# A change to a kernel

A Trainium2 kernel in raw Bass. Each change is traced through the code before it is run; then its result is given, and at the end why.

## The inputs

From the reference program:

~~~python
D_MODEL = 1024
BATCH = 1
SEQ = 256
DEPTH = 2
N_GROUPS = 4
MIX_HEADS = 4
HEAD_DIM = D_MODEL // (N_GROUPS * MIX_HEADS)
GROUP_WIDTH = MIX_HEADS * HEAD_DIM
MIX_WIDTH = N_GROUPS * GROUP_WIDTH
Q_BLOCK = 128
MLSTM_CHUNK = 64
MLSTM_CONV = 4
NSA_CMP_BLOCK = 32
NSA_CMP_STRIDE = 16
NSA_SEL_BLOCK = 64
NSA_N_SEL = 16
NSA_WINDOW = 512
NUM_BUCKETS = 32
MAX_DISTANCE = 128
D_FF = 2816
N_EXPERTS = 8
TOP_K = 2
D_FF_EXPERT = 3584
MOE_ROW_BLOCK = 128
NORM_EPS = 1e-6
MASK_VALUE = 1e30
N_DENSE = (DEPTH + 1) // 2
N_MOE = DEPTH // 2
IN_WIDTHS = (2 * GROUP_WIDTH, GROUP_WIDTH, GROUP_WIDTH, 2 * MIX_HEADS,
             GROUP_WIDTH, GROUP_WIDTH, GROUP_WIDTH, MIX_HEADS,
             GROUP_WIDTH, GROUP_WIDTH, GROUP_WIDTH,
             GROUP_WIDTH, 6 * HEAD_DIM, 3 * MIX_HEADS)
IN_WIDTH = sum(IN_WIDTHS)
kernel_name = "hybrid_parallel_heads_mlstm_fox_sb_nsa_moe"
~~~

The reference program's inputs, by name, type and shape:

~~~text
x: float32 [1, 256, 1024]
c: float32 [1, 1024]
rel_bias: float32 [32, 4]
ada_w: float32 [2, 1024, 6144]
ada_b: float32 [2, 6144]
norm1_g: float32 [2, 1024]
norm2_g: float32 [2, 1024]
w_in: float32 [2, 1024, 3224]
w_out: float32 [2, 1024, 1024]
mlstm_conv_w: float32 [2, 4, 512]
mlstm_gate_b: float32 [2, 8]
mlstm_out_g: float32 [2, 256]
fox_f_b: float32 [2, 4]
fox_q_g: float32 [2, 64]
fox_k_g: float32 [2, 64]
nsa_q_g: float32 [2, 64]
nsa_k_g: float32 [2, 3, 64]
nsa_cmp_pos: float32 [2, 32, 64]
nsa_cmp_wk: float32 [2, 2048, 64]
nsa_cmp_wv: float32 [2, 2048, 64]
nsa_gate_b: float32 [2, 12]
ffn_wg: float32 [1, 1024, 2816]
ffn_wu: float32 [1, 1024, 2816]
ffn_wd: float32 [1, 2816, 1024]
moe_router_w: float32 [1, 1024, 8]
moe_router_b: float32 [1, 8]
moe_wg: float32 [1, 8, 1024, 3584]
moe_wu: float32 [1, 8, 1024, 3584]
moe_wd: float32 [1, 8, 3584, 1024]
~~~

## The kernel

This version passes the check below. Parts that the changes do not touch are left out, as marked.

~~~python
from contextlib import ExitStack
import concourse.bass as bass
from concourse import mybir
F32 = mybir.dt.float32
U32 = mybir.dt.uint32
ALU = mybir.AluOpType
ACT = mybir.ActivationFunctionType
AX = mybir.AxisListType
D = 1024
KC = D // 128
TT = 2
S = 256
DEPTH = 2
H = 4
# ... lines 15 to 17 left out
N_EXP = 8
# ... lines 19 to 21 left out
RING = 7
LOADS = 21
BLK = 128
OVER = 3
# ... lines 26 to 33 left out
CONST_W = _at
# ... lines 35 to 86 left out
assert sorted(i for k, i in PE_ORDER if k == "third") == list(range(NH)) and sum(k == "finish" for k, _ in DVE_ORDER) == 5
# ... lines 88 to 99 left out
FIRST_EXPERT = len(SEQ)
assert FIRST_EXPERT % RING == 0 and LOADS % RING == 0
class Step:
    def __init__(self, w, tile, y, loads, rounds, first, last, begin, end):
        self.w, self.tile, self.y, self.loads, self.rounds = w, tile, y, loads, rounds
        self.first, self.last, self.begin, self.end = first, last, begin, end
# ... lines 106 to 108 left out
def expert_steps(tile, rounds):
    return [Step(w, tile, 0, [3 * u + p for p in range(3)], rounds, True, True, u == 0, u == 6)
            for u, (_, w) in enumerate(FE_UNITS)]
class Ordered:
    def __init__(self, eng, own):
        self.eng, self.own, self.n, self.base = eng, own, {}, {}
    def __call__(self, ins, sem=None):
        sem = self.own if sem is None else sem
        key = id(sem)
        self.n[key] = self.n.get(key, 0) + 1
        ins.then_inc(sem, 1)
        self.eng.wait_ge(sem, self.n[key] + self.base.get(key, 0))
    def also(self, sem):
        self.n[id(sem)] = self.n.get(id(sem), 0) + 1
        self.eng.sem_inc(sem, 1)
def program(nc, t, out):
    ctx = ExitStack()
    with ctx:
        def sb(name, shape, dt=F32):
            return ctx.enter_context(nc.sbuf_tensor(name, shape, dt))
        def sem(name):
            return ctx.enter_context(nc.semaphore(name))
# ... lines 131 to 136 left out
        const = sb("const", [128, CONST_W])
# ... lines 138 to 140 left out
        table = sb("table", [32, H])
        onehot, future = (hT[0:p, 2 * k:2 * k + 2, :].rearrange("p a n -> p (a n)") for k, p in enumerate((32, H)))
        negm = sb("neg_m_run", [H, S])
        ccol = sb("c_col", [128, KC])
# ... lines 145 to 147 left out
        scaleA = sb("mod_scale", [128, 2, KC])
        gate = sb("gate_rows", [128, 2, D])
# ... lines 150 to 156 stand in the diff
        rs = sb("rstd", [128, 32])
        prob = sb("prob", [128, 2, 384])
# ... lines 159 to 166 left out
        reverse = pf[:, 384:512]
# ... lines 168 to 201 left out
        rw = sb("router_w", [128, KC, N_EXP])
# ... lines 203 to 209 left out
        lg, top8, topf, tw = listed(TT, N_EXP), listed(TT, 8), listed(TT, 8), listed(TT, 4)
        wts = listed(TT, N_EXP + 1)
        picked = listed(TT, N_EXP)
        rank = listed(TT, N_EXP + 1)
        wtmp = listed(40)
        overi = sb("overflow_experts", [1, 8], mybir.dt.int32)
        pick = [acc[:, 0, 256 * q:256 * q + 256].rearrange("p (t n) -> p t n", t=TT) for q in range(2)]
        pickT = [acc[:, 1, 256 * q:256 * q + 256].rearrange("p (t n) -> p t n", t=TT) for q in range(2)]
        ysb = fT[:, :, :].rearrange("p a n -> p (a n)")
        scratch = nc.dram_tensor("rel_scratch", [H, 512], F32)
        ps = [ctx.enter_context(nc.psum_tensor(f"bank{i}", [128, 512], F32)) for i in range(8)]
        def cst(name, p=128):
            a, w = CONST[name]
            return const[0:p, a:a + w]
        def prm(l, name, p0=0, p1=128):
            a, w = PAR[name]
            return par[p0:p1, l, a:a + w]
# ... lines 227 to 232 stand in the diff
        bias_ready = sem("bias_ready")
        gate_w_in = sem("gate_w_in")
# ... lines 235 to 240 left out
        vec_seq = sem("vec_seq")
        act_seq = sem("act_seq")
# ... lines 243 to 305 left out
        wout_done = sem("wout_done")
        x_mixed = sem("x_mixed")
# ... lines 308 to 314 stand in the diff
        over_ready = sem("over_ready")
        x_final = sem("x_final")
# ... lines 317 to 321 left out
        def loaded(eng, n, base=0):
            eng.wait_ge(ring_full[slot_of(n)], base * 16 + 16 * (n // RING + 1))
        def slot_view(i, w):
            return ring[:, slot_of(i), 0:KC * w].rearrange("p (k n) -> p k n", k=KC)
        def slot_down(i, w):
            return ring[:, slot_of(i), 0:(w // 128) * D].rearrange("p (f n) -> p f n", n=D)
# ... lines 328 to 342 stand in the diff
                sp.dma_start(dst, src).then_inc(ring_full[slot_of(n)], 16)
            def swiglu_load(n, m, c0, w, j, base=0):
                if j < 2:
                    put(n, slot_view(n, w), m[:, c0:c0 + w].rearrange("(k p) n -> p k n", p=128), base)
                else:
                    put(n, slot_down(n, w), m[c0:c0 + w, :].rearrange("(f p) n -> p f n", p=128), base)
            def gate_weights(l):
                sp.dma_start(wgate[:, :, :], t["w_gates"][l].rearrange("(k p) n -> p k n", p=128)).then_inc(gate_w_in, 16)
            def side_loads(l):
                sp.dma_start(gate[:, 0, :], t["ada_b"][l:l + 1, 2 * D:3 * D].to_broadcast([128, D])).then_inc(layer_in, 16)
# ... lines 353 to 360 stand in the diff
                    sp.wait_ge(x_mixed, TT)
                    gate_weights(1)
# ... lines 363 to 370 left out
            sp.dma_start(rw[:, :, :], t["moe_router_w"][0].rearrange("(k p) n -> p k n", p=128)).then_inc(router_in, 16)
            experts = [t[n].rearrange("a e r c -> (a e r) c") for n in ("moe_wg", "moe_wu", "moe_wd")]
            def expert_loads(e, base):
                for u, (c0, w) in enumerate(FE_UNITS):
                    for j, rows in enumerate((D, D, D_FE)):
                        swiglu_load(3 * u + j, experts[j][bass.ds(e * rows, rows), :], c0, w, j, base)
            first = FIRST_EXPERT // RING
            with sp.Fori(0, N_EXP) as e:
# ... lines 379 to 390 stand in the diff
        def _(pool):
            do = Ordered(pool, pool_seq)
            for a in (vpad[:, :, :], vblk[:, :, :], pc[:, :, :, :]):
                do(nc.gpsimd.memset(a, 0.0))
            do(nc.gpsimd.memset(mv[:, :, :, DH:DH + 1], 1.0))
# ... lines 396 to 402 stand in the diff
                return act.activation(rs[0:p, 0:cols], small[0:p, 32:32 + cols], ACT.Exp, scale=-0.5)
# ... lines 404 to 410 stand in the diff
                if n == 0:
                    act.wait_ge(rel_ready, 1)
                    act.dma_start(scratch.ap(), relrow[:, :]).then_inc(rel_saved, 16)
                    act.dma_start(gate[:, 1, :], t["ada_b"][0:1, 5 * D:6 * D].to_broadcast([128, D])).then_inc(gate2_in, 16)
                if n == 2:
                    act.dma_start(gate[:, 1, :], t["ada_b"][1:2, 5 * D:6 * D].to_broadcast([128, D])).then_inc(gate2_in, 16)
# ... lines 417 to 421 left out
            def mixer(l):
                for n, (c, g) in enumerate(GROUPS):
# ... lines 424 to 426 left out
                    if c is None:
                        do(act.activation(graw[:, :], b[0:36, 0:S], ACT.Copy))
                        do(act.activation(ng[:, :, 0:12], b[:, 256:288].rearrange("p (a n) -> p a n", a=2)[:, :, 0:12], ACT.Copy), proj_evac)
                    elif c == 0:
                        do(act.activation(qkraw[:, 2 * g:2 * g + 2, 3:3 + S], halves, ACT.Copy), proj_evac)
                    elif c == 1:
                        do(act.activation(mv[:, g, :, 0:DH], b[:, 0:256].rearrange("p (h d) -> p h d", h=H), ACT.Copy))
                        do(act.activation(mo[:, g, :], b[:, 256:512], ACT.Copy), proj_evac)
                    elif c == 2:
                        do(act.activation(fqk[:, g, :, :], b[:, :].rearrange("p (h d) -> p h d", h=8), ACT.Copy), proj_evac)
                    elif c == 3:
                        do(act.activation(fv[:, g, :], b[:, 0:256], ACT.Copy), proj_evac)
                    elif c == 4:
                        do(act.activation(sT[:, 2 * g:2 * g + 2, :], halves, ACT.Copy, scale=1.0 if g else DH ** -0.5), proj_evac)
                    elif c == 5:
                        do(act.activation(sv[:, g, :], b[:, 0:256], ACT.Copy))
                        do(act.activation(nqk[:, g, 0:4, :], b[:, 256:512].rearrange("p (h d) -> p h d", h=H), ACT.Copy), proj_evac)
                    elif g == 0:
                        do(act.activation(kvT[:, :], b[:, 0:S], ACT.Copy), proj_evac)
                    else:
                        kv = b[:, 0:256].rearrange("p (a b d) -> p a b d", a=2, b=2)
                        do(act.activation(nqk[:, g - 1, 4:6, :], kv[:, :, 0, :], ACT.Copy))
                        do(act.activation(nqk[:, g - 1, 6, :], kv[:, 0, 0, :], ACT.Copy))
                        do(act.activation(nv[:, g - 1, :, :], kv[:, :, 1, :], ACT.Copy), proj_evac)
# ... lines 451 to 499 left out
                for k in ACT_CHUNKS:
                    act.wait_ge(mixT_done, KC * l + (k | 1) + 1)
                    do(act.activation(hT[:, k, :], ps[k // 2][:, 256 * (k % 2):256 * (k % 2) + 256], ACT.Copy,
                                      scale=prm(l, "out_g")[:, k:k + 1]), mixT_act)
            def swiglu(f, steps, base, do, after=lambda j: None):
                for j in range(len(steps) + 1):
                    if j < len(steps):
                        st = steps[j]
                        act.wait_ge(f["g"], base + j + 1)
                        if st.last:
                            act.sem_inc(ring_free[slot_of(st.loads[0])], 1)
                        if j:
                            act.wait_ge(f["h"], base + j)
                        do(act.activation(hsig[:, 0:st.w], ps[4][:, 0:st.w], ACT.Tanh, scale=0.5), f["tanh"])
                    if j:
                        w = steps[j - 1].w
                        act.wait_ge(f["T"], base + j)
                        if j >= 3:
                            act.wait_ge(f["d"], base + j - 2)
                        do(act.activation(hbT[:, (j - 1) % 2, 0:w], ps[6][:, 0:w], ACT.Copy), f["T_evac"])
                    after(j)
            def gathered_in(f, tile, count, do):
                act.wait_ge(f["gathered"], count)
# ... lines 523 to 531 stand in the diff
                act.wait_ge(rel_saved, 16)
                sc = scratch.ap()
                for h in range(H):
                    for col, w, at in ((0, 128, 128), (128, 256, 0)):
                        src = bass.AP(sc.tensor, h * 512 + at, [[1, 128], [1, w]])
                        act.dma_start(bias[:, h, col:col + w], src).then_inc(bias_in, 16)
            act.wait_ge(vec_seq, 1)
# ... lines 539 to 541 left out
            swiglu(ffn, dense_steps(), 0, do)
            norm(1, 0)
            mixer(1)
            norm(1, 1)
# ... lines 546 to 575 stand in the diff
            def transpose_norm(n):
                pe.wait_ge(xn_ready, n + 1)
# ... lines 578 to 582 left out
            def ada_reduce(l, c):
                pe.wait_ge(acc_ready, 12 * l + c + 1)
                if l:
                    pe.wait_ge(mod_evac, 12 * l + c)
                elif c >= 2:
                    pe.wait_ge(mod_evac, c - 1)
                b = ps[7] if l else ps[6 + c % 2]
                if c in (4, 5, 10, 11):
                    last = mm(b[:, :], ones_all, acc[:, c % 2, :], start=True, stop=True)
                else:
                    for q in range(4):
                        last = mm(b[:, q:q + 1], acc[:, c % 2, 128 * q:128 * q + 128], ones, start=True, stop=True)
# ... lines 595 to 601 stand in the diff
                pe.wait_ge(gate_w_in, 16 * (l + 1))
                for n, (c, g) in enumerate(GROUPS):
# ... lines 604 to 633 left out
                    if g == (2 if c == 6 else 1):
                        pe.wait_ge(proj_done, NG * l + n + 1)
                        pe.sem_inc(ring_free[slot_of(i)], 1)
# ... lines 637 to 641 left out
                                                           ident[0:w_, 0:w_])
                        last.then_inc(gate_T, 1)
# ... lines 644 to 655 stand in the diff
                            for q in range(2):
                                for tt in range(TT):
# ... lines 658 to 662 left out
                def first(i):
# ... lines 664 to 682 left out
                    else:
                        r = slice(DH * (h % 2), DH * (h % 2) + DH)
# ... lines 685 to 796 left out
                for half in range(2):
# ... lines 798 to 804 left out
                    pe.wait_ge(wout_done, 4 * l + 2 * half + 2)
                    pe.sem_inc(ring_free[slot_of(i)], 1)
            def swiglu(f, steps, base, before_up=lambda j: None, before_down=lambda j: None, after=lambda j: None):
                def up(j, part):
# ... lines 809 to 812 left out
                    if j:
                        pe.wait_ge(f["h"], base + j)
# ... lines 815 to 818 left out
                def turn(j):
                    pe.wait_ge(f["h"], base + j + 1)
# ... lines 821 to 823 left out
                def down(j):
                    st = steps[j]
                    nf = st.w // 128
                    if st.first:
                        loaded(pe, st.loads[2], st.rounds)
                    pe.wait_ge(f["T_evac"], base + j + 1)
                    for half in range(2):
                        for q in range(nf):
                            last = mm(ps[st.y + half][:, :], hbT[:, j % 2, 128 * q:128 * q + 128],
                                      slot_down(st.loads[2], st.w)[:, q, 512 * half:512 * half + 512],
                                      start=st.begin and q == 0, stop=st.end and q == nf - 1)
                    last.then_inc(f["d"], 1)
                def free_down(j):
                    if steps[j].last:
                        pe.wait_ge(f["d"], base + j + 1)
                        pe.sem_inc(ring_free[slot_of(steps[j].loads[2])], 1)
# ... lines 840 to 854 left out
            def gather(f, q, count, added=None):
                pe.wait_ge(f["onehot"], count)
                for tt in range(TT):
                    last = nc.tensor.transpose(ps[7][:, 128 * tt:128 * tt + 128], pick[q][:, tt, :], ident)
                last.then_inc(f["turned"], 1)
                if added is not None:
                    pe.wait_ge(f["added"], added)
                for k in range(KC):
                    for tt in range(TT):
                        last = mm(ps[2 + k // 4][:, 128 * (k % 4):128 * (k % 4) + 128], xn[:, tt, 128 * k:128 * k + 128],
# ... lines 865 to 878 stand in the diff
            transpose_norm(1)
            pe.wait_ge(hT_act, 8)
            pe.wait_ge(hT_vec, 8)
            swiglu(ffn, dense_steps(), 0, after=lambda j: ada_reduce(1, j - 2) if 2 <= j < 12 else None)
# ... lines 883 to 901 left out
            gather(moe, 0, 1)
            first = FIRST_EXPERT // RING
            with pe.Fori(0, N_EXP // 2) as i:
                def before_up(j):
                    if j in (0, 7):
                        pe.wait_ge(moe["in_act"], i * 2 + (j // 7 + 1))
# ... lines 908 to 915 stand in the diff
                        return
                    if u == 1:
                        scatter(moe, 1 - q, 0, i * 2 + (q + 1), i * 2 + (q + 1))
                    if u == 2:
                        scatter(moe, 1 - q, 1, i * 2 + (q + 1), i * 2 + (q + 1), i * 4 + (2 * q + 1))
                    if u == 3:
                        gather(moe, 1 - q, i * 2 + (q + 2), i * 4 + (2 * q + 2))
                swiglu(moe, expert_steps(0, i * 6 + first) + expert_steps(1, i * 6 + (first + 3)), i * 14, before_up, before_down, after)
            for half in range(2):
# ... lines 925 to 945 stand in the diff
            do(TS(cond[:, :], cond[:, :], 1.0, None, ALU.add))
            do(V.reciprocal(cond[:, :], cond[:, :]))
            do(TTop(cond[:, :], cond[:, :], ccol[:, :], ALU.mult))
            def ada_sum(l, c):
                i = AT[(l, "ada", c)]
                loaded(dve, i)
                if 12 * l + c >= 2:
                    dve.wait_ge(acc_reduced, 12 * l + c - 1)
                w, a = slot_view(i, 512), acc[:, c % 2, :]
                do(TS(a, w[:, 0, :], cond[:, 0:1], None, ALU.mult))
                for k in range(1, KC):
                    ins = STT(a, w[:, k, :], cond[:, k:k + 1], a, ALU.mult, ALU.add)
                    do(ins, acc_ready if k == KC - 1 else None)
                dve.sem_inc(ring_free[slot_of(i)], 1)
            def ada_take(l, c):
                dve.wait_ge(acc_reduced, 12 * l + c + 1)
                b = ps[7] if l else ps[6 + c % 2]
                if c in (4, 5, 10, 11):
                    if c == 4:
                        dve.wait_ge(layer_in, 48 * (l + 1))
                    if c == 10:
                        dve.wait_ge(gate2_in, 16 * (l + 1))
                    g = gate[:, c // 6, 512 * (c % 2):512 * (c % 2) + 512]
                    do(TTop(g, b[:, :], g, ALU.add), mod_evac)
                else:
                    do(TTop(modc[:, 4 * c:4 * c + 4], b[:, 0:4], prm(l, "ada_b")[:, 4 * c:4 * c + 4], ALU.add), mod_evac)
            def mod_scale(l, which):
                sc = modc[:, 24 * which + 8:24 * which + 16]
                do(STT(scaleA[:, which, :], sc, 1.0, prm(l, "norm2" if which else "norm1"), ALU.add, ALU.mult), mod_ready)
# ... lines 975 to 986 left out
            def sumsq(src, dst, n):
                for a in range(0, n, 8):
                    m = min(8, n - a)
                    sq = wide[0:src.shape[0], 0:m * DH].rearrange("p (a d) -> p a d", d=DH)
                    do(TTop(sq, src[:, a:a + m, :], src[:, a:a + m, :], ALU.mult))
                    last = V.tensor_reduce(dst[:, a:a + m], sq, AX.X, ALU.add)
                    if a + m < n:
                        do(last)
# ... lines 995 to 1012 stand in the diff
                do(TS(gz[:, :], graw[0:8, :], gb[0:8, :], None, ALU.add))
                do(TS(ig0[:, :], graw[32:36, :], gb[32:36, :], None, ALU.add))
                nb = prm(l, "nsa_gate_b").rearrange("p (o n) -> p o n", o=1).to_broadcast([128, TT, 12])
                do(TTop(ng[:, :, 0:12], ng[:, :, 0:12], nb, ALU.add))
                do(STT(gl[:, :], gz[:, :], -1.0, gz[:, :], ALU.mult, ALU.max), gate_abs)
                dve.wait_ge(gate_ln, l + 1)
                do(STT(gz[:, :], gz[:, :], 0.0, gl[:, :], ALU.min, ALU.subtract))
# ... lines 1020 to 1022 left out
                do(TTop(ucap, cumf[0:H, :], ig0, ALU.subtract))
                do(V.tensor_tensor_scan(negm[:, :], ucap, ucap, 0.0, ALU.min, ALU.min))
                do(TTop(ucap, ig0, cumf[0:H, :], ALU.subtract))
                do(TTop(nmrow, negm[:, :], cumf[0:H, :], ALU.subtract), gate_rows)
# ... lines 1027 to 1030 left out
                for q in range(4):
                    o = conv[:, q, :]
                    do(TS(o, qkraw[:, q, 3:3 + S], cw[:, 4 * q:4 * q + 1], None, ALU.mult))
                    for j in range(1, 4):
                        ins = STT(o, qkraw[:, q, 3 - j:3 - j + S], cw[:, 4 * q + j:4 * q + j + 1], o, ALU.mult, ALU.add)
# ... lines 1036 to 1040 left out
                if l == 0:
                    dve.wait_ge(bias_turned, 1)
                    for h in range(H):
# ... lines 1044 to 1049 stand in the diff
                ada_sum0(7)
                dve.wait_ge(proj_evac, NG * l + 7)
# ... lines 1052 to 1058 left out
                do(TTop(fall, fall, bc(rs[:, 0:16], DH), ALU.mult), fox_norm)
# ... lines 1060 to 1075 left out
                for n in range(NCMP):
                    last = TTop(cmpx[:, :, n], kvT[:, 16 * n:16 * n + 32], prm(l, "cmp_pos"), ALU.add)
# ... lines 1078 to 1081 left out
                def part1(i):
                    kind, h = HEADS[i]
                    e = probs[i % 4]
                    if kind == "stick":
                        b = ps[i % 4][:, 0:384]
                        dve.wait_ge(stick_sp, N_STICK * l + h + 1)
                        do(STT(e, b, 0.0, e, ALU.max, ALU.add))
                        do(STT(e, cst("strict_T"), 0.0, e, ALU.is_ge, ALU.mult), stick_masked)
# ... lines 1090 to 1093 left out
                    if kind == "mlstm":
                        m = ps[2 + i % 2]
                        mask = cst("causal_T")
                        do(TTop(e[:, 0:256], m[:, 0:256], mask[:, 0:256], ALU.add))
                        do(TTop(e[:, 256:384], m[:, 128:256], mask[:, 256:384], ALU.add), head_shift)
# ... lines 1099 to 1121 left out
                def finish(gi):
# ... lines 1123 to 1126 left out
                    dst = [mix[:, tt, cols:cols + 256].rearrange("p (h d) -> p h d", h=H) for tt in range(TT)]
# ... lines 1128 to 1204 left out
                def cmp_weights(_):
# ... lines 1206 to 1210 left out
                    do(TTop(s3, s3, g0, ALU.mult))
                    do(TTop(pcv, pcv, bc(small[:, 16:24], NCMP), ALU.mult))
                    for tt in range(TT):
                        valid = cst("valid_cmp")[:, NCMP * tt:NCMP * tt + NCMP].rearrange("p (o n) -> p o n", o=1).to_broadcast([128, H, NCMP])
                        do(TTop(pc[:, tt, :, 0:NCMP], pc[:, tt, :, 0:NCMP], valid, ALU.mult), cmp_probs if tt else None)
# ... lines 1216 to 1228 left out
                for half in range(2):
                    for tt in range(TT):
                        dve.wait_ge(wout_done, 4 * l + 2 * half + tt + 1)
                        xs = x[:, tt, 512 * half:512 * half + 512]
                        do(TTop(wide[:, 0:512], ps[4 + 2 * half + tt][:, :], gate[:, 0, 512 * half:512 * half + 512], ALU.mult))
                        do(TTop(xs, xs, wide[:, 0:512], ALU.add), x_mixed if half == 1 else None)
            def swiglu(f, steps, base, do, between=lambda j: None):
                for j, st in enumerate(steps):
                    sg, hb = hsig[:, 0:st.w], hbuf[:, j % 2, 0:st.w]
                    dve.wait_ge(f["tanh"], base + j + 1)
                    if j >= 2:
                        dve.wait_ge(f["T"], base + j - 1)
                    do(STT(hb, sg, 1.0, ps[4][:, 0:st.w], ALU.add, ALU.mult))
                    dve.wait_ge(f["u"], base + j + 1)
                    if st.last:
                        dve.sem_inc(ring_free[slot_of(st.loads[1])], 1)
                    do(STT(hb, hb, 0.5, ps[5][:, 0:st.w], ALU.mult, ALU.mult), f["h"])
                    between(j)
            def onehot_of(f, q, e, do, shift=0.0):
                for tt in range(TT):
                    r = rank[:, tt, bass.ds(e, 1)]
                    if shift:
                        do(TS(wtmp[:, tt:tt + 1], r, -shift, None, ALU.add))
                        r = wtmp[:, tt:tt + 1]
                    do(TS(pick[q][:, tt, :], cst("iota"), r, None, ALU.is_equal), f["onehot"] if tt else None)
            def gathered_in(f, q, count, do):
                dve.wait_ge(f["turned"], count)
                do(V.tensor_copy(pickT[q], ps[7][:, 0:256].rearrange("p (t n) -> p t n", t=TT)), f["turn_evac"])
                dve.wait_ge(f["gathered"], count)
                for k in range(4, KC):
                    do(TS(hT[:, k, 128 * q:128 * q + 128], ps[3][:, 128 * (k - 4):128 * (k - 4) + 128], scaleA[:, 1, k:k + 1],
# ... lines 1260 to 1271 stand in the diff
                do(TTop(xs, xs, wide[:, 0:512], ALU.add), x_final if half == 1 else None)
            mixer(0)
            normalise(1)
            modulate(1, 1)
            def modulation(j):
                c = j - 1
                if 0 <= c < 12:
                    ada_sum(1, c)
                if 1 <= c < 11:
                    ada_take(1, c - 1)
                if c in (4, 10):
                    mod_scale(1, c // 10)
            swiglu(ffn, dense_steps(), 0, do, modulation)
            for tt in range(TT):
                dve.wait_ge(ffn["d"], TT * len(FF_UNITS) - 1 + tt)
                for half in range(2):
                    add_residual(tt, half, ps[2 * tt + half][:, :])
# ... lines 1289 to 1294 stand in the diff
                do(V.max(top8[:, tt, :], lg[:, tt, :]))
                do(V.max_index(topi[:, tt, :], top8[:, tt, :], lg[:, tt, :]))
            do(V.tensor_copy(topf[:, :, :], topi[:, :, :]))
            do(TTop(tw[:, :, 0:1], top8[:, :, 1:2], top8[:, :, 0:1], ALU.subtract), router_shift)
# ... lines 1299 to 1301 left out
            do(TTop(tw[:, :, 2:3], tw[:, :, 0:1], tw[:, :, 1:2], ALU.mult))
            iota8 = cst("iota")[:, 0:N_EXP]
            for tt in range(TT):
                w, p, one = wts[:, tt, 1:N_EXP + 1], picked[:, tt, :], wtmp[:, 0:N_EXP]
                do(TS(p, iota8, topf[:, tt, 0:1], None, ALU.is_equal))
                do(TS(w, p, tw[:, tt, 1:2], None, ALU.mult))
# ... lines 1308 to 1318 stand in the diff
            do(TTop(rk, rk, ps[6][:, 0:16].rearrange("p (t n) -> p t n", t=TT), ALU.add))
            onehot_of(moe, 0, 0, do)
            o_one, o_is, o_run, o_tmp, o_id = (wtmp[0:1, 8 * k:8 * k + 8] for k in range(5))
            do(V.memset(o_one, 1.0))
            do(TS(o_is, ps[6][0:1, 16:24], float(BLK), None, ALU.is_gt))
            do(V.tensor_tensor_scan(o_run, o_one, o_is, 0.0, ALU.mult, ALU.add))
            for k in range(OVER):
                do(TS(o_tmp, o_run, float(k + 1), None, ALU.is_equal))
                do(TTop(o_tmp, o_tmp, o_is, ALU.mult))
                do(TTop(o_tmp, o_tmp, cst("iota", 1)[:, 0:N_EXP], ALU.mult))
                do(V.tensor_reduce(o_id[:, k:k + 1], o_tmp, AX.X, ALU.add))
# ... lines 1330 to 1341 stand in the diff
                    if j == 7:
                        y_out(moe, i * 14 + 7, doe)
                    if u == 1:
                        onehot_of(moe, 1 - q, i * 2 + (q + 1), doe)
                        add_in(moe, 0, i * 2 + q, i * 4 + (2 * q + 1), doe)
                    if u == 2:
                        add_in(moe, 1, i * 2 + q, i * 4 + (2 * q + 2), doe)
                    if u == 3:
                        gathered_in(moe, 1 - q, i * 2 + (q + 2), doe)
                swiglu(moe, expert_steps(0, 0) + expert_steps(1, 0), i * 14, doe, between)
                y_out(moe, i * 14 + 14, doe)
                assert doe.n[id(moe["vec_seq"])] == per, doe.n[id(moe["vec_seq"])]
            for half in range(2):
# ... lines 1355 to 1378 stand in the diff
    import math
    import numpy as np
    f = np.float32
    c = np.zeros((128, CONST_W), f)
    def put(name, a):
        at, w = CONST[name]
        assert a.shape[1] == w, name
# ... lines 1386 to 1400 left out
    onehot = ((np.arange(32)[:, None] == bucket[None, :]).astype(f))
    future = np.ascontiguousarray(np.broadcast_to(np.where(dist < 0, big, f(0)), (H, 512)))
# ... lines 1403 to 1405 left out
    return c, onehot, future
# ... lines 1407 to 1456 left out
~~~

## The check

Each version is built for the chip and then run in the instruction-level simulator with its race detector on. The run must end, and the outputs must be finite and agree with the reference within bounds. A version can fail by a data race, a semaphore race, a deadlock, NaN or inf, wrong values, a read of memory that it has not written, or a refusal by the build. The simulator fills memory that was never written with NaN and refuses most reads of bytes that still belong to an earlier tile.

## Change 1, to the kernel above

~~~diff
--- before.py
+++ after.py
@@ -150,7 +150,6 @@
         cmp_region = sb("cmp_region", [128, 32 * DH])
         cmpw = cmp_region[:, :].rearrange("p (j d) -> p j d", d=DH)
         nT = cmp_region[:, 0:4 * S].rearrange("p (v n) -> p v n", n=S)
-        yacc = cmp_region[:, :].rearrange("p (t n) -> p t n", t=TT)
         pcT = cmp_region[:, 6 * S:7 * S].rearrange("p (t n) -> p t n", t=TT)
         small = sb("small", [128, 64])
         ss = sb("sumsq", [128, 32])
@@ -227,6 +226,7 @@
         ident, ones = cst("ident"), cst("ones")
         ones_all, minus_all = (cst(n).to_broadcast([128, 128]) for n in ("ones", "minus_ones"))
         const_in = sem("const_in")
+        x_in = sem("x_in")
         rel_saved = sem("rel_saved")
         bias_in = sem("bias_in")
         bias_turned = sem("bias_turned")
@@ -308,7 +308,7 @@
         ffn = {n: sem("ffn_" + n) for n in ("g", "u", "tanh", "h", "T", "T_evac", "d", "seq")}
         moe, over = ({n: sem(f"{p}_{n}") for n in (
             "g", "u", "tanh", "h", "T", "T_evac", "d", "onehot", "turned", "turn_evac", "gathered", "in_act", "in_vec",
-            "y_act", "y_vec", "scattered", "added", "act_seq", "vec_seq", "act_left",
+            "y_0", "y_1", "scattered", "added", "act_seq", "vec_seq", "act_left",
             "vec_left")} for p in ("moe", "over"))
         picked_ready = sem("picked_ready")
         rank_done = sem("rank_done")
@@ -328,15 +328,9 @@
         block = ctx.enter_context(nc.Block())
         @block.sync
         def _(sp):
-            sp.dma_start(const[:, :], t["const"]).then_inc(const_in, 16)
+            for dst, src in ((ccol[:, :], "c_cols"), (table[:, :], "rel_bias"), (onehot, "onehot"), (future, "future"), (const[:, :], "const")):
+                sp.dma_start(dst, t[src]).then_inc(const_in, 16)
             sp.dma_start(par[:, :, :], t["par"].rearrange("l p n -> p l n")).then_inc(const_in, 16)
-            sp.dma_start(onehot, t["onehot"]).then_inc(const_in, 16)
-            sp.dma_start(reverse, t["reverse"]).then_inc(const_in, 16)
-            sp.dma_start(future, t["future"]).then_inc(const_in, 16)
-            sp.dma_start(table[:, :], t["rel_bias"]).then_inc(const_in, 16)
-            sp.dma_start(ccol[:, :], t["c_cols"]).then_inc(const_in, 16)
-            for tt in range(TT):
-                sp.dma_start(x[:, tt, :], t["x"][0, tt * 128:tt * 128 + 128, :]).then_inc(const_in, 16)
             def put(n, dst, src, base=0):
                 if n >= RING or not isinstance(base, int):
                     sp.wait_ge(ring_free[slot_of(n)], base + n // RING)
@@ -353,8 +347,12 @@
                 sp.dma_start(cmpw[0:DH, :, :], t["nsa_cmp_wk"][l].rearrange("(j d) e -> d j e", d=DH)).then_inc(layer_in, 16)
                 sp.dma_start(cmpw[DH:128, :, :], t["nsa_cmp_wv"][l].rearrange("(j d) e -> d j e", d=DH)).then_inc(layer_in, 16)
             for n, (l, kind, c) in enumerate(SEQ):
+                if n == 1:
+                    for tt in range(TT):
+                        sp.dma_start(x[:, tt, :], t["x"][0, tt * 128:tt * 128 + 128, :]).then_inc(x_in, 16)
                 if n == 4:
                     gate_weights(0)
+                    sp.dma_start(reverse, t["reverse"]).then_inc(x_in, 16)
                 if n == RING:
                     side_loads(0)
                 if (l, kind, c) == (0, "ffn", 9):
@@ -379,12 +377,13 @@
                 expert_loads(e, e * 3 + first)
             sp.wait_ge(over_ready, 1)
             n_over = sp.value_load(overi[0:1, OVER:OVER + 1], min_val=0, max_val=OVER)
-            with sp.Fori(0, OVER) as i:
-                with sp.If(i < n_over):
-                    e = sp.value_load(overi[0:1, bass.ds(i, 1)], min_val=0, max_val=N_EXP - 1)
-                    expert_loads(e, i * 3 + (first + 3 * N_EXP))
+            with sp.If(n_over > 0):
+                with sp.Fori(0, OVER) as i:
+                    with sp.If(i < n_over):
+                        e = sp.value_load(overi[0:1, bass.ds(i, 1)], min_val=0, max_val=N_EXP - 1)
+                        expert_loads(e, i * 3 + (first + 3 * N_EXP))
+            sp.wait_ge(x_final, 2 * TT)
             for tt in range(TT):
-                sp.wait_ge(x_final, TT + tt + 1)
                 sp.dma_start(out[0, tt * 128:tt * 128 + 128, :], x[:, tt, :]).then_inc(out_saved, 16)
             sp.wait_ge(out_saved, 16 * TT)
         @block.gpsimd
@@ -396,7 +395,7 @@
         @block.scalar
         def _(act):
             do = Ordered(act, act_seq)
-            act.wait_ge(const_in, 144)
+            act.wait_ge(const_in, 96)
             act.activation(cond[:, :], ccol[:, :], ACT.Exp, scale=-1.0).then_inc(cond_exp, 1)
             def rstd(n, p, cols, width):
                 do(act.activation(small[0:p, 32:32 + cols], ss[0:p, 0:cols], ACT.Ln, scale=1.0 / width, bias=epsb[0:p, :]))
@@ -404,7 +403,9 @@
             def norm(l, which):
                 n = 2 * l + which
                 for tt in range(TT):
-                    if n:
+                    if n == 0:
+                        act.wait_ge(x_in, 16 * TT)
+                    else:
                         act.wait_ge(x_mixed if which else x_final, TT * (n // 2 + which - 1) + tt + 1)
                     do(act.activation(dump, x[:, tt, :], ACT.Square, accum_out=ss[:, tt:tt + 1]))
                 do(rstd(n, 128, TT, D), x_sumsq)
@@ -523,9 +524,6 @@
                 for k in range(4):
                     do(act.activation(hT[:, k, 128 * tile:128 * tile + 128], ps[2][:, 128 * k:128 * k + 128], ACT.Identity,
                                       scale=scaleA[:, 1, k:k + 1], bias=modc[:, 24 + k:25 + k]), f["in_act"] if k == 3 else None)
-            def y_out(f, downs, do):
-                act.wait_ge(f["d"], downs)
-                do(act.activation(ysb[:, 0:512], ps[0][:, :], ACT.Copy), f["y_act"])
             epsb = small[:, 63:64]
             dump = fT[:, :, :].rearrange("p k n -> p (k n)")
             def relative_bias():
@@ -546,30 +544,27 @@
             act.wait_ge(router_shift, 1)
             do(act.activation(tw[:, :, 0:1], tw[:, :, 0:1], ACT.Exp), router_exp)
             gathered_in(moe, 0, 1, do)
-            act.sem_inc(moe["y_act"], 1)
             with act.Fori(0, N_EXP // 2) as i:
                 doe = Ordered(act, moe["act_seq"])
                 doe.base = {id(moe["act_seq"]): i * 6, id(moe["tanh"]): i * 14, id(moe["T_evac"]): i * 14,
-                            id(moe["in_act"]): i * 2 + 1, id(moe["y_act"]): i * 2 + 1}
+                            id(moe["in_act"]): i * 2 + 1}
                 def after(j):
                     if j in (3, 10):
                         gathered_in(moe, 1 - j // 7, i * 2 + (j // 7 + 2), doe)
-                    if j in (7, 14):
-                        y_out(moe, i * 14 + j, doe)
                 swiglu(moe, expert_steps(0, 0) + expert_steps(1, 0), i * 14, doe, after)
                 assert doe.n[id(moe["act_seq"])] == 6
             act.wait_ge(over_ready, 1)
             n_over = act.value_load(overi[0:1, OVER:OVER + 1], min_val=0, max_val=OVER)
-            with act.Fori(0, OVER) as i:
-                with act.If(i < n_over):
-                    doe = Ordered(act, over["act_seq"])
-                    doe.base = {id(over["act_seq"]): i * 3, id(over["tanh"]): i * 7, id(over["T_evac"]): i * 7,
-                                id(over["in_act"]): i, id(over["y_act"]): i}
-                    gathered_in(over, 0, i + 1, doe)
-                    swiglu(over, expert_steps(0, 0), i * 7, doe)
-                    y_out(over, i * 7 + 7, doe)
-                    act.sem_inc(over["act_left"], 1)
-                    assert doe.n[id(over["act_seq"])] == 3
+            with act.If(n_over > 0):
+                with act.Fori(0, OVER) as i:
+                    with act.If(i < n_over):
+                        doe = Ordered(act, over["act_seq"])
+                        doe.base = {id(over["act_seq"]): i * 3, id(over["tanh"]): i * 7, id(over["T_evac"]): i * 7,
+                                    id(over["in_act"]): i}
+                        gathered_in(over, 0, i + 1, doe)
+                        swiglu(over, expert_steps(0, 0), i * 7, doe)
+                        act.sem_inc(over["act_left"], 1)
+                        assert doe.n[id(over["act_seq"])] == 3
         @block.tensor
         def _(pe):
             mm = nc.tensor.matmul
@@ -595,7 +590,7 @@
                 last.then_inc(acc_reduced, 1)
             def mixer(l):
                 transpose_norm(2 * l)
-                for c in range(4) if l == 0 else (10, 11):
+                for c in range(4) if l == 0 else ():
                     ada_reduce(l, c)
                 pe.wait_ge(hT_act, 4 * (2 * l + 1))
                 pe.wait_ge(hT_vec, 4 * (2 * l + 1))
@@ -644,12 +639,15 @@
                     if (l, n) == (0, 5):
                         pe.wait_ge(gate_cols, 1)
                         pe.wait_ge(bias_in, 8 * 16)
+                        pe.wait_ge(x_in, 16 * (TT + 1))
                         for h in range(H):
                             last = mm(ps[4 + h][:, 0:384], reverse, bias[:, h, :], start=True, stop=True)
                         last.then_inc(bias_turned, 1)
                         pe.wait_ge(bias_ready, 1)
                     if n in ADA_AFTER and l == 0:
                         ada_reduce(l, ADA_AFTER[n])
+                    if n in (5, 7) and l:
+                        ada_reduce(l, 10 + n // 6)
                     if n == 13:
                         pe.wait_ge(fox_norm, l + 1)
                         for a in range(2):
@@ -865,14 +863,14 @@
                                   pick[q][:, tt, :], start=tt == 0, stop=tt == TT - 1)
                 last.then_inc(f["gathered"], 1)
             def scatter(f, q, half, y_count, turns, added=None):
-                pe.wait_ge(f["y_vec" if half else "y_act"], y_count)
+                pe.wait_ge(f["y_1" if half else "y_0"], y_count)
                 pe.wait_ge(f["turn_evac"], turns)
                 if added is not None:
                     pe.wait_ge(f["added"], added)
                 for tt in range(TT):
                     last = mm(ps[2 + tt][:, :], pickT[q][:, tt, :], ysb[:, 512 * half:512 * half + 512], start=True, stop=True)
                 last.then_inc(f["scattered"], 1)
-            pe.wait_ge(const_in, 144)
+            pe.wait_ge(const_in, 96)
             mm(ps[0][0:H, :], table[:, :], onehot, start=True, stop=True).then_inc(rel_row, 1)
             pe.wait_ge(rel_ready, 1)
             mixer(0)
@@ -908,8 +906,8 @@
                         pe.wait_ge(moe["in_vec"], i * 2 + (j // 7 + 1))
                 def before_down(j):
                     if j in (0, 7):
-                        pe.wait_ge(moe["y_act"], i * 2 + (j // 7 + 1))
-                        pe.wait_ge(moe["y_vec"], i * 2 + (j // 7 + 1))
+                        pe.wait_ge(moe["y_0"], i * 2 + (j // 7 + 1))
+                        pe.wait_ge(moe["y_1"], i * 2 + (j // 7 + 1))
                 def after(j):
                     q, u = divmod(j, 7)
                     if j == 14:
@@ -925,21 +923,22 @@
                 scatter(moe, 1, half, N_EXP + 1, N_EXP, 2 * N_EXP + half)
             pe.wait_ge(over_ready, 1)
             n_over = pe.value_load(overi[0:1, OVER:OVER + 1], min_val=0, max_val=OVER)
-            with pe.Fori(0, OVER) as i:
-                with pe.If(i < n_over):
-                    gather(over, 0, i + 1)
-                    pe.wait_ge(over["in_act"], i + 1)
-                    pe.wait_ge(over["in_vec"], i + 1)
-                    swiglu(over, expert_steps(0, i * 3 + (first + 3 * N_EXP)), i * 7)
-                    scatter(over, 0, 0, i + 1, i + 1)
-                    scatter(over, 0, 1, i + 1, i + 1, i * 2 + 1)
+            with pe.If(n_over > 0):
+                with pe.Fori(0, OVER) as i:
+                    with pe.If(i < n_over):
+                        gather(over, 0, i + 1)
+                        pe.wait_ge(over["in_act"], i + 1)
+                        pe.wait_ge(over["in_vec"], i + 1)
+                        swiglu(over, expert_steps(0, i * 3 + (first + 3 * N_EXP)), i * 7)
+                        scatter(over, 0, 0, i + 1, i + 1)
+                        scatter(over, 0, 1, i + 1, i + 1, i * 2 + 1)
         @block.vector
         def _(dve):
             do = Ordered(dve, vec_seq)
             V = nc.vector
             TTop, TS, STT = V.tensor_tensor, V.tensor_scalar, V.scalar_tensor_tensor
             do(V.memset(small[:, 63:64], EPS))
-            dve.wait_ge(const_in, 144)
+            dve.wait_ge(const_in, 96)
             dve.wait_ge(rel_row, 1)
             do(TTop(relrow[:, :], ps[0][0:H, :], future, ALU.add), rel_ready)
             dve.wait_ge(cond_exp, 1)
@@ -995,18 +994,18 @@
                 return last
             def mixer(l):
                 ada_sum0, ada_take0 = ((lambda c: ada_sum(0, c)), (lambda c: ada_take(0, c))) if l == 0 else (lambda c: None,) * 2
+                if l == 0:
+                    ada_sum(0, 0)
                 normalise(2 * l)
                 do(V.memset(qkraw[:, :, 0:3], 0.0))
                 if l == 0:
                     for c in range(4):
-                        ada_sum(0, c)
+                        if c:
+                            ada_sum(0, c)
                         if c:
                             ada_take(0, c - 1)
                     ada_take(0, 3)
                     mod_scale(0, 0)
-                else:
-                    ada_take(1, 10)
-                    ada_take(1, 11)
                 modulate(2 * l, 0)
                 dve.wait_ge(proj_evac, NG * l + 1)
                 gb = prm(l, "gate_bias")
@@ -1044,6 +1043,9 @@
                         do(V.tensor_copy(bias[:, h, :], ps[4 + h][:, 0:384]), bias_ready if h == H - 1 else None)
                 dve.wait_ge(conv_tanh, l + 1)
                 do(STT(mqkT[:, :, :], mqkT[:, :, :], 1.0, conv[:, :, :], ALU.add, ALU.mult), mqk_ready)
+                if l:
+                    ada_take(1, 10)
+                    ada_take(1, 11)
                 ada_take0(4)
                 ada_sum0(6)
                 ada_take0(5)
@@ -1260,12 +1262,14 @@
                           modc[:, 24 + k:25 + k], ALU.mult, ALU.add), f["in_vec"] if k == KC - 1 else None)
             def y_out(f, downs, do):
                 dve.wait_ge(f["d"], downs)
-                do(V.tensor_copy(ysb[:, 512:1024], ps[1][:, :]), f["y_vec"])
+                for half in range(2):
+                    c = slice(512 * half, 512 * half + 512)
+                    do(TTop(ysb[:, c], ps[half][:, :], gate[:, 1, c], ALU.mult), f["y_1" if half else "y_0"])
             def add_in(f, half, column, count, do):
                 dve.wait_ge(f["scattered"], count)
                 for tt in range(TT):
-                    ya = yacc[:, tt, 512 * half:512 * half + 512]
-                    do(STT(ya, ps[2 + tt][:, :], wts[:, tt, bass.ds(column, 1)], ya, ALU.mult, ALU.add), f["added"] if tt else None)
+                    xs = x[:, tt, 512 * half:512 * half + 512]
+                    do(STT(xs, ps[2 + tt][:, :], wts[:, tt, bass.ds(column, 1)], xs, ALU.mult, ALU.add), f["added"] if tt else None)
             def add_residual(tt, half, y):
                 xs, g = x[:, tt, 512 * half:512 * half + 512], gate[:, 1, 512 * half:512 * half + 512]
                 do(TTop(wide[:, 0:512], y, g, ALU.mult))
@@ -1289,6 +1293,10 @@
             mixer(1)
             normalise(3)
             modulate(3, 1)
+            do(V.memset(rank[:, :, :], 1000.0))
+            do(V.memset(wts[:, :, 0:1], 0.0))
+            do(V.memset(pickT[1], 0.0))
+            do(V.memset(ysb, 0.0))
             dve.wait_ge(router_done, 1)
             for tt in range(TT):
                 do(TTop(lg[:, tt, :], ps[7][:, 8 * tt:8 * tt + 8], prm(1, "router_b"), ALU.add))
@@ -1308,11 +1316,6 @@
                 do(TS(one, iota8, topf[:, tt, 1:2], None, ALU.is_equal))
                 do(STT(w, one, tw[:, tt, 2:3], w, ALU.mult, ALU.add))
                 do(TTop(p, p, one, ALU.add), picked_ready if tt else None)
-            do(V.memset(rank[:, :, :], 1000.0))
-            do(V.memset(wts[:, :, 0:1], 0.0))
-            do(V.memset(pickT[1], 0.0))
-            do(V.memset(ysb, 0.0))
-            do(V.memset(yacc[:, :, :], 0.0))
             dve.wait_ge(rank_done, 1)
             rk = rank[:, :, 0:N_EXP]
             do(STT(rk, picked[:, :, :], -1000.0, rk, ALU.mult, ALU.add))
@@ -1330,12 +1333,13 @@
             do(V.tensor_copy(o_id[:, OVER:OVER + 1], o_run[:, 7:8]))
             do(V.tensor_copy(overi[0:1, 0:OVER + 1], o_id[:, 0:OVER + 1]), over_ready)
             gathered_in(moe, 0, 1, do)
-            dve.sem_inc(moe["y_vec"], 1)
+            dve.sem_inc(moe["y_0"], 1)
+            dve.sem_inc(moe["y_1"], 1)
             per = 26
             with dve.Fori(0, N_EXP // 2) as i:
                 doe = Ordered(dve, moe["vec_seq"])
                 doe.base = {id(moe["vec_seq"]): i * per, id(moe["h"]): i * 14, id(moe["onehot"]): i * 2 + 1,
-                            id(moe["turn_evac"]): i * 2 + 1, id(moe["in_vec"]): i * 2 + 1, id(moe["y_vec"]): i * 2 + 1,
+                            id(moe["turn_evac"]): i * 2 + 1, id(moe["in_vec"]): i * 2 + 1, id(moe["y_0"]): i * 2 + 1, id(moe["y_1"]): i * 2 + 1,
                             id(moe["added"]): i * 4}
                 def between(j):
                     q, u = divmod(j, 7)
@@ -1355,24 +1359,23 @@
                 add_in(moe, half, N_EXP, 2 * N_EXP + half + 1, do)
             n_over = dve.value_load(overi[0:1, OVER:OVER + 1], min_val=0, max_val=OVER)
             per_over = 15
-            with dve.Fori(0, OVER) as i:
-                with dve.If(i < n_over):
-                    e = dve.value_load(overi[0:1, bass.ds(i, 1)], min_val=0, max_val=N_EXP - 1)
-                    doe = Ordered(dve, over["vec_seq"])
-                    doe.base = {id(over["vec_seq"]): i * per_over, id(over["h"]): i * 7, id(over["onehot"]): i,
-                                id(over["turn_evac"]): i, id(over["in_vec"]): i, id(over["y_vec"]): i,
-                                id(over["added"]): i * 2}
-                    onehot_of(over, 0, e, doe, float(BLK))
-                    gathered_in(over, 0, i + 1, doe)
-                    swiglu(over, expert_steps(0, 0), i * 7, doe)
-                    y_out(over, i * 7 + 7, doe)
-                    for half in range(2):
-                        add_in(over, half, e + 1, i * 2 + (half + 1), doe)
-                    dve.sem_inc(over["vec_left"], 1)
-                    assert doe.n[id(over["vec_seq"])] == per_over, doe.n[id(over["vec_seq"])]
-            for tt in range(TT):
-                for half in range(2):
-                    add_residual(tt, half, yacc[:, tt, 512 * half:512 * half + 512])
+            with dve.If(n_over > 0):
+                with dve.Fori(0, OVER) as i:
+                    with dve.If(i < n_over):
+                        e = dve.value_load(overi[0:1, bass.ds(i, 1)], min_val=0, max_val=N_EXP - 1)
+                        doe = Ordered(dve, over["vec_seq"])
+                        doe.base = {id(over["vec_seq"]): i * per_over, id(over["h"]): i * 7, id(over["onehot"]): i,
+                                    id(over["turn_evac"]): i, id(over["in_vec"]): i, id(over["y_0"]): i, id(over["y_1"]): i,
+                                    id(over["added"]): i * 2}
+                        onehot_of(over, 0, e, doe, float(BLK))
+                        gathered_in(over, 0, i + 1, doe)
+                        swiglu(over, expert_steps(0, 0), i * 7, doe)
+                        y_out(over, i * 7 + 7, doe)
+                        for half in range(2):
+                            add_in(over, half, e + 1, i * 2 + (half + 1), doe)
+                        dve.sem_inc(over["vec_left"], 1)
+                        assert doe.n[id(over["vec_seq"])] == per_over, doe.n[id(over["vec_seq"])]
+            dve.sem_inc(x_final, TT)
 _RAW = ["x", "ada_w", "ada_b", "w_in", "w_out", "rel_bias", "nsa_cmp_wk", "nsa_cmp_wv", "ffn_wg", "ffn_wu", "ffn_wd",
         "moe_router_w", "moe_wg", "moe_wu", "moe_wd"]
 def constants():
~~~

### Trace

1. Hunks in order.
- `yacc` view of `cmp_region` removed.
- New semaphore `x_in`.
- `y_act`/`y_vec` become `y_0`/`y_1`.
- SP start: `ccol`, `table`, `onehot`, `future`, `const`, `par` on `const_in`; `x` moved to n == 1 and `reverse` to n == 4, both on `x_in`.
- SP tail: outer `If(n_over > 0)`, one `x_final` wait of 4.
- ACT: `const_in` 96; `norm` waits `x_in` 32 when n == 0; `y_out` removed; outer `If`.
- PE: reduces of c = 10, 11 moved into group loop n = 5, 7 of layer 1; `x_in` 48 before `reverse`; `scatter` on `y_0`/`y_1`; `const_in` 96; outer `If`.
- DVE: `const_in` 96; `ada_sum(0, 0)` before `normalise`; takes of 10, 11 later; `y_out` writes both halves times `gate`; `add_in` adds into `x`; memsets moved earlier; final residual replaced by `dve.sem_inc(x_final, TT)`.

2. `const_in` count. The tuple holds five DMAs and `par` is the sixth: 6 * 16 = 96. All three waits ask for 96, the whole total, so no partial mix can satisfy them. The first readers use `table`, `onehot`, `future`, `ccol`, `const`: all inside the six.

3. `x_in` count. Increments: two `x` DMAs at n == 1 give 32, and `reverse` at n == 4 gives another 16, total 48. PE waits `16 * (TT + 1)` = 48, the full sum. ACT waits `16 * TT` = 32, a prefix. Does anything hold back the `reverse` DMA until ACT has passed its wait? On SP the order is: n = 0 put; n = 1 `x` DMA twice, put; n = 2 put; n = 3 put; n = 4 `gate_weights(0)`, then `reverse`. `put` waits on `ring_free` only if `n >= RING or not isinstance(base, int)`. RING is 7 and n is 0 to 3 with an integer base, so no wait is executed. `gate_weights(0)` has no wait either. All three DMAs can be in flight at once.

4. Would queue order save it? The Trainium skill's DMA page says completion is not FIFO per issuing engine, that a DMA increments its semaphore by +1 per participating engine, and that two in-flight DMAs sharing one semaphore can let a wait for the first pass on the second's early increments. Example: first `x` tile 16, second `x` tile 8 of 16, `reverse` 8 of 16: sum 32. ACT then runs `act.activation(dump, x[:, tt, :], ACT.Square, ...)` for tt = 1 with part of `x[:, 1, :]` not landed. The intermediate ring loads of n = 1 to 3 make the mix unlikely in time, but nothing orders it. This wait can be met by different sets of increments.

5. Is there another ACT wait before this read that covers `x`? `const_in` no longer includes `x`. The activation `cond_exp` and the relative bias path carry no `x` dependency. The printed norm loop has only the `x_in` wait for n == 0. The suspicion stands.

6. Prefix waits elsewhere, for comparison. `gate_w_in` 16 * (l + 1): the second load follows `sp.wait_ge(x_mixed, TT)`, so it is ordered behind the first's use. `ring_full` is per slot, and reissue waits for `ring_free`. `gate2_in` is issued for n = 2 only after layer 0's later work. `bias_in` waits for 128, its total. `x_in` is the only printed semaphore with an ungated later DMA behind a prefix wait.

7. Layer 1 reduces. At n = 5: 10 + 0 = 10; at n = 7: 10 + 1 = 11. `ada_reduce(1, 10)` needs `acc_ready` 23 and `mod_evac` 22; `ada_take(1, 9)` at j = 11 of the dense loop brings `mod_evac` to 22. `ada_reduce(1, 11)` needs `mod_evac` 23, from `ada_take(1, 10)`, which DVE reaches after `conv_tanh` and before its `proj_evac` NG + 7 wait. DVE needs groups before that to be evacuated; the tanh lines on ACT are left out, so the cycle question cannot be completed there. Layer 0's PE stops at n = 5 for `bias_ready`, earlier in the DVE order, and its `ada_take0(4)` stands at the same place as the new takes. No printed line closes a cycle.

8. Expert loop counts on DVE. `vec_seq` per trip: 14 from swiglu, 2 from `onehot_of`, 4 from `add_in`, 6 from `gathered_in` = 26; `y_out` signals only `y_0`, `y_1`. The assert holds. Overflow: 7 + 3 + 3 + 2 = 15, equal to `per_over`. ACT: 3 per `gathered_in`, 6 and 3, as asserted.

9. `y_0`, `y_1`: seeded to 1 each, base i * 2 + 1, then +1 at j = 7 and 14. PE at trip 0, j = 0 waits 1, at j = 7 waits 2; last trip i = 3 ends at 9 = N_EXP + 1, which the tail scatter asks for. The old `ysb` bytes are read by a scatter whose `scattered` count DVE has waited for in `add_in` before the next `y_out`. Operands: one PSUM and one SBUF input on DVE, legal.

10. In-place `x`. Its ACT readers in norm(1, 1) finish before `x_sumsq`, so `add_in` comes later. Values: (y * gate) scattered, weighted, and added to `x` equals the earlier sum times gate, since gate is the same on all rows. `x_final`: dense part 2, final `sem_inc` 2, total 4 = 2 * TT; every preceding `add_in` was waited for by `Ordered`.

11. Moved memsets. `ysb` is `fT`, also ACT's `dump`; that write precedes `x_sumsq`. `pickT[1]` lies in `acc`, last read by reduce 11, taken by DVE in mixer(1). `rank` and `wts` column 0 are written before their later uses.

12. Outer `If(n_over > 0)`: all four engines load the same value, and each skips the same body, so counts stay matched.

13. Ranking. The earliest event and the only demonstrated fault is ACT's first `x_in` 32 wait with 48 possible increments from three unordered DMAs. The detector should report it as a semaphore race before anything from the later stages; the same fault could be shown as a race on `x`. The moved reduces carry a smaller residual doubt. The forecast is failure by a semaphore race.

Verdict before the run: it fails with a semaphore race (chance of passing: 12 in 100).

### Result

The version failed with a semaphore race.

~~~text
SemaphoreRace: Activation (I-475) waits for semaphore $101 x_in >= 32, which can be met by SP (I-59) (incremented it to 16), SP (I-60) (incremented it to 32) and also by SP (I-60) (incremented it to 32), SP (I-65) (incremented it to 48): on hardware the wait may pass after either.
~~~

## Trying a fix

Steps 3 and 4 found it: Activation (I-475) asks x_in for 32, meant for the x loads SP (I-59) and SP (I-60), but the ungated reverse load SP (I-65) raises the same semaphore to 48. Reverse needs its own semaphore; step 6 found no second printed case.

~~~diff
--- before.py
+++ after.py
@@ -228,4 +228,5 @@
         const_in = sem("const_in")
         x_in = sem("x_in")
+        reverse_in = sem("reverse_in")
         rel_saved = sem("rel_saved")
         bias_in = sem("bias_in")
@@ -353,5 +354,5 @@
                 if n == 4:
                     gate_weights(0)
-                    sp.dma_start(reverse, t["reverse"]).then_inc(x_in, 16)
+                    sp.dma_start(reverse, t["reverse"]).then_inc(reverse_in, 16)
                 if n == RING:
                     side_loads(0)
@@ -640,5 +641,5 @@
                         pe.wait_ge(gate_cols, 1)
                         pe.wait_ge(bias_in, 8 * 16)
-                        pe.wait_ge(x_in, 16 * (TT + 1))
+                        pe.wait_ge(reverse_in, 16)
                         for h in range(H):
                             last = mm(ps[4 + h][:, 0:384], reverse, bias[:, h, :], start=True, stop=True)
~~~

x_in now totals 32 and ACT waits for all of it; reverse_in totals 16 and PE waits for all of it before the only printed matmul that reads reverse. That matmul does not read x, so PE loses no needed order. One more semaphore is needed, which likely fits. The main risk is a hidden fault in the moved layer 1 reduces or memsets, whose neighbouring lines are left out. Chance of passing: 80 in 100.

The patched version failed with a data race.

~~~text
RaceCondition: Single-core race (core 0)
READ(x_res) without proper synchronization with prior op WRITE(x_res) which is DVE instruction #977, but this READ is only synchronized with DVE instructions through #976. The current op is SDMA packets on HWDGE queue of SP (qSPDynamicHW) engines 0,1,2,3,4,5,6,7,8,9,10,11,12,13,14,15 (#250 on engine 0).
Prior Instruction I-6665 : DVE TensorScalarPtr wait:S[vec_seq]>=513 out=[dt.float32@x_res_set+1536:[[2048, 128], [1, 512]]] in=[dt.float32@bank3_set:[[512, 128], [1, 512]], dt.float32@prob_set+73:[[768, 128], [1, 1]], dt.float32@x_res_set+1536:[[2048, 128], [1, 512]]] op0=AluOpType.mult reverse0=False op1=AluOpType.add reverse1=False apply_transpose=False is_tensor_scalar_addr=False is_scalar_tensor_tensor=True is_tensor_tensor_scan=False negate_second_output=False  update:S[moe_added]++1
[cut]
~~~

### A second try, on top of the first

The x_in race is gone; the fault it hid shows: SP's output DMA reads x_res, and only DVE #976 is ordered before it, not #977. I-6665, at offset 1536 = 1024 + 512, is the tail add_in's write for tt = 1, half = 1, raising moe_added. The four trips end moe_added at 4 * 4 = 16, but the outer `do` has no base for it, so its tail waits ask for 1 and 2, already met. Change 1 replaced the residual, whose `Ordered` waits on later DVE work hid this, with `dve.sem_inc(x_final, TT)`. DVE must wait for 17 and 18 before it; a base of 2 * N_EXP supplies both. The printed loop objects already carry bases; no other printed outer `do` call follows a loop that raised its semaphore. The message is cut after moe_added's update.

~~~diff
--- before.py
+++ after.py
@@ -1357,4 +1357,5 @@
                 y_out(moe, i * 14 + 14, doe)
                 assert doe.n[id(moe["vec_seq"])] == per, doe.n[id(moe["vec_seq"])]
+            do.base[id(moe["added"])] = 2 * N_EXP
             for half in range(2):
                 add_in(moe, half, N_EXP, 2 * N_EXP + half + 1, do)
~~~

The two tail writes raise moe_added to 17 and 18, and DVE waits for exactly those before it raises x_final, so the output DMA follows all writes of x. PE's tail scatters ask for 16 and 17, which agrees with the base and leaves no cycle. Execution had already reached the output DMA. What remains is a wrong value or a fault in the overflow path. Chance of passing: 90 in 100.

The patched version passed the check.

The run confirms the separate `reverse_in` and the base of `2 * N_EXP` together, in the simulator only, since the patched version was not run on a chip. The patch cures both faults and keeps the whole change. DVE's new wait for 18 gives the order that the output lacked. The output did not need the wait for 17, since the message shows DVE work through #976 already ordered before the output DMA; the second try's "must wait for 17 and 18" is stricter than needed. PE drops its wait for `x`. The run's result does not show whether the overflow bodies were entered. The printed code shows no further place to mend.

## Why change 1 failed

The first rule is in the Trainium skill's DMA page and in the message: completion is not FIFO per issuing engine, and in-flight DMAs on one semaphore can fill each other's count. On a chip `act.activation(dump, x[:, tt, :], ACT.Square, ...)` could therefore read stale bytes of `x`, so harm is possible there. No chip run shows it. Before the change all nine startup DMAs counted on `const_in`, and each printed wait on it asked for the whole 144.

The second rule follows from `Ordered` and the Trainium skill's PSUM page: a wait orders a write only if it cannot be met before the increment of that write, or of later work on the same in-order engine, and a sequencer-only increment with no such wait or drain before it is no completion signal for earlier engine work. The outer `do` counted `added` from 0, so its two tail waits on `added` held nothing back. Before the change the residual's own DVE writes of `x`, each followed by a wait on its increment, came after the last add, and the `x_final` increments were attached to them.

The trace in hindsight. Steps 3 and 4 decided the first run.

Step 10 is false: "every preceding `add_in` was waited for by `Ordered`". The loop leaves `added` at 16, while `do` counted from base 0. The run of the first try showed this as a data race on `x`. Step 13's "only demonstrated fault" inherits the slip, though its forecast of which fault comes first held.

Step 7 partly rested on left-out lines; the patched version keeps the moved reduces and its simulator run ended, which settles that doubt for the simulator only.

To carry over. When DMAs share a semaphore, find for each wait the increments that it does not count: each must be ordered after the wait, or after the increments that the wait counts. When a final consumer is replaced by a bare `sem_inc`, check that an explicit drain stands before it or that some wait before it cannot be met until the last write is done; a wait on that write's own increment must count from the semaphore's current value.
